# A change to a kernel

A Trainium2 kernel in Tile. Each change is traced through the code before it is run; then its result is given, and at the end why.

## The inputs

From the reference program:

~~~python
D_MODEL = 1024
BATCH = 1
SEQ = 512
DEPTH = 1
N_META = 16
EPS = 1e-6
D_FF = 2816
MLA_HEADS = 8
MLA_Q_RANK = 256
MLA_KV_RANK = 128
MLA_NOPE = 64
MLA_ROPE = 32
MLA_V = 64
ROPE_THETA = 10000.0
Q_BLOCK = 128
GDN_HEADS = 8
GDN_DK = 64
GDN_DV = 64
CONV_K = 4
CHUNK = 64
SPLITS = (MLA_Q_RANK, MLA_KV_RANK, MLA_ROPE,
          GDN_HEADS * GDN_DK, GDN_HEADS * GDN_DK, GDN_HEADS * GDN_DV,
          GDN_HEADS, GDN_HEADS, GDN_HEADS * GDN_DV,
          D_MODEL, D_MODEL)
D_IN = sum(SPLITS)
GDN_CONV_CH = 2 * GDN_HEADS * GDN_DK + GDN_HEADS * GDN_DV
HEAD_DIM = 64
D_MIX = D_MODEL
A_HEADS = D_MIX // 2 // HEAD_DIM
A_KV = A_HEADS // 4
B_HEADS = D_MIX // 2 // HEAD_DIM
B_KV = B_HEADS // 4
D_A = A_HEADS * HEAD_DIM
D_B = B_HEADS * HEAD_DIM
KV_A = A_KV * HEAD_DIM
KV_B = B_KV * HEAD_DIM
N_HEADS_TOTAL = A_HEADS + B_HEADS
SWA_WINDOW = 128
ATTN_BLOCK = 128
CMP_LEN = 32
CMP_STRIDE = 16
CMP_HIDDEN = 256
SEL_LEN = 64
SEL_TOPK = 16
NSA_WINDOW = 512
NSA_Q_CHUNK = 32
def setup_inputs(seed=0):
    out = dict(first_inputs(seed))
    for name, value in second_inputs(seed + 1).items():
        if name != "x":
            out[name + "_2"] = value
    return out
def setup_inputs(seed=0):
    import zlib
    import numpy as np
    out = dict(_drawn_inputs(seed))
    spreads = {}
    factors = {'ffn1_norm': 5.821,
     'mix_norm': 4.563,
     'q_norm': 8.0,
     'kv_norm': 8.0,
     'gdn_norm': 7.908,
     'ffn2_norm': 7.483,
     'final_norm': 2.902,
     'b_ada_2': 8.0,
     'norm_gain_2': 5.818,
     'b_nsa_gate_2': 8.0,
     'q_gain_a_2': 8.0,
     'k_gain_a_2': 8.0,
     'sinks_2': 49.783,
     'q_gain_b_2': 8.0,
     'k_gain_cmp_2': 8.0,
     'k_gain_sel_2': 8.0,
     'k_gain_win_2': 8.0,
     'cmp_pos_k_2': 8.0,
     'cmp_pos_v_2': 3.282,
     'w_cmp_k1_2': 5.766,
     'w_cmp_k2_2': 5.322,
     'rel_bias_2': 4.322}
    for name, (base, spread) in spreads.items():
        noise = np.random.default_rng([zlib.crc32(name.encode()), seed]).standard_normal(out[name].shape)
        drawn = base * np.exp(spread * noise) if base else spread * noise
        out[name] = __import__('jax').numpy.asarray(drawn.astype(out[name].dtype))
    for name, factor in factors.items():
        out[name] = (out[name] * factor).astype(out[name].dtype)
    return out
~~~

## The kernel

This version passes the check below. Parts that the changes do not touch are left out, as marked.

~~~python
import math
from contextlib import ExitStack
from itertools import chain
import numpy as np
import concourse.bass as bass
import concourse.tile as tile
from concourse import mybir
F32 = mybir.dt.float32
F32R = mybir.dt.float32r
U8 = mybir.dt.uint8
AF = mybir.ActivationFunctionType
ALU = mybir.AluOpType
AX = mybir.AxisListType
PSUM = bass.MemoryType.PSUM
DRAM = bass.MemoryType.DRAM
NM = 16
S = 512
NT = S + NM
D = 1024
KD = 8
FF = 2816
KF = FF // 128
HF = KF // 2
EPS = 1e-6
BIG = 1e30
XB = [(NM + 128 * i, 128) for i in range(4)]
MB = (0, NM)
HALVES = [(0, 264), (264, 264)]
FULL = [(0, 512)]
BA_C, Q_C, K_C, V_C, CQ_C, CKV_C, Z_C, GM_C, GG_C = "ba", "q", "k", "v", "cq", "ckv", "z", "gm", "gg"
WIN_ORDER = ["k0", "k1", "k2", "k3", "q0", "q1", "q2", "q3", "v0", "v1", "v2", "v3", "cq0", "cq1", "ckv", "ba",
             "z0", "z1", "z2", "z3"] + [f"gm{i}" for i in range(8)] + [f"gg{i}" for i in range(8)]
def _cols(w, m):
    k = w.shape[0] // 128
    n = w.shape[1] // 128
    return np.ascontiguousarray(w.reshape(k, 128, n, 128).transpose(2, 1, 0, 3))
def _vec(v):
    return np.ascontiguousarray(v.reshape(-1, 128).T)
class Pack:
    def __init__(self):
        self.parts, self.at, self.n = [], {}, 0
    def add(self, name, a):
        a = np.asarray(a, np.float32).reshape(128, -1)
        self.at[name] = (self.n, a.shape[1])
        self.parts.append(a)
        self.n += a.shape[1]
    def get(self):
        return np.ascontiguousarray(np.concatenate(self.parts, 1))
def _t5_bucket(n):
    n = np.maximum(n, 0)
    nf = np.maximum(n, 1).astype(np.float32)
    large = 16 + (np.log(nf / np.float32(16)) / np.float32(math.log(8.0)) * np.float32(16)).astype(np.int32)
    return np.where(n < 16, n, np.minimum(large, 31))
# ... lines 54 to 72 left out
    cm = np.zeros((128, NT), np.float32)
# ... lines 74 to 98 left out
    for lv in range(7):
# ... lines 100 to 105 left out
def prep(inp):
# ... lines 107 to 119 left out
    blocks = []
# ... lines 121 to 137 left out
    names = ["qa", "ka", "va", "za", "qb", "kc", "vc", "ks", "vs", "kw", "vw", "zb", "gb"]
    seg = {n: w[:, o[i]:o[i + 1]] for i, n in enumerate(names)}
    a["w2t"] = np.ascontiguousarray(np.concatenate([seg[n] for n in ["qa", "ka", "va", "ks", "vs", "qb", "kw", "vw", "gb"]], 1)
                                    .reshape(KD, 128, 512 * 3 + 280))
# ... lines 142 to 163 left out
    cat = {}
    for i, c in enumerate(packs):
        a[f"cst{i}"] = c.get()
        cat.update(c.at)
    a["msk"] = masks
    return a, v.at, cat
def weave(main, side=(), rate=1.0):
    side, due = iter(side), 0.0
    for _ in main:
        due += rate
        while due >= 1:
            next(side, None)
            due -= 1
    for _ in side:
        pass
def body(tc, A, out, VAT, CAT, tap=lambda name, ap: None):
    nc = tc.nc
    V, SC, G, T, SY = nc.vector, nc.scalar, nc.gpsimd, nc.tensor, nc.sync
    es = ExitStack()
    def pool(name, bufs=1, side="left", st=es, **k):
        return st.enter_context(tc.tile_pool(name=name, bufs=bufs, side=side, **k))
    def scope():
        st = ExitStack()
        es.callback(st.close)
        return st
    const = pool("const")
    psum = pool("psum", 1, space=PSUM)
# ... lines 191 to 194 left out
    def col(t, at, n, j=None):
        o, w = at[n]
        return t[:, o:o + w] if j is None else t[:, o + j:o + j + 1]
    cst = const.tile([128, A["cst0"].shape[1]], F32, name="cst")
    vec = const.tile([128, A["vec"].shape[1]], F32, name="vec")
    C = lambda n: col(cst, CAT, n)
    W = lambda n, j=None: col(vec, VAT, n, j)
# ... lines 202 to 204 left out
    hT = hp.tile([128, KD, NT], F32, name="hT")
    SY.dma_start(out=vec, in_=A["vec"])
    turn = {}
    ALL = "01234567"
    def bank(group=ALL):
        i = turn.get(group, 0)
        turn[group] = i + 1
        b = group[i % len(group)]
        return psum.tile([128, 512], F32, tag="b" + b, name="b" + b)
    feed, fed = [], []
    def split_weights(src, shape):
        n = int(np.prod(shape[1:]))
        raw = wp.tile([128, 1024], F32, tag="wraw", name="wraw", bufs=4)
        hi = wp.tile([128, 1024], F32R, tag="whi", name="whi", bufs=2)
        lo = wp.tile([128, 1024], F32R, tag="wlo", name="wlo", bufs=2)
        if len(shape) == 3:
            v3 = lambda t: t[:, :n].rearrange("p (a b) -> p a b", a=shape[1])
        else:
            v3 = lambda t: t[:, :n]
        SY.dma_start(out=v3(raw), in_=src)
        SC.activation(hi[:, :n], raw[:, :n], AF.Copy)
        V.tensor_sub(lo[:, :n], raw[:, :n], hi[:, :n].bitcast(F32))
        return v3(hi), v3(lo)
    AHEAD = 1
    def prefetch(n):
        while feed and len(fed) < n:
            fed.append(split_weights(*feed.pop(0)))
    def next_w():
        prefetch(AHEAD + 1)
        return fed.pop(0)
    def feed_block(src, K, step=8):
        for o in range(0, K, step):
            n = min(step, K - o)
            feed.append((src[:, o:o + n], (128, n, 128)))
    def split_x(hi, lo, src, scale=None):
        if scale is None:
            SC.activation(hi, src, AF.Copy)
            V.tensor_sub(lo, src, hi.bitcast(F32))
        else:
            SC.activation(hi, src, AF.Copy, scale=scale)
            V.scalar_tensor_tensor(lo, src, scale, hi.bitcast(F32), op0=ALU.mult, op1=ALU.subtract)
    def mm3(ps, wh, wl, xh, xl, start, stop):
        T.matmul(ps, lhsT=wh, rhs=xh, start=start, stop=False)
        T.matmul(ps, lhsT=wh, rhs=xl, start=False, stop=False)
        T.matmul(ps, lhsT=wl, rhs=xh, start=False, stop=stop)
    def mm_steps(banks, K, xh, xl, halves):
        k = 0
        while k < K:
            wh, wl = next_w()
            n = wh.shape[1]
            for kk in range(n):
                c = k + kk
                for b, (o, m) in zip(banks, halves):
                    T.matmul(b[:, :m], lhsT=wh[:, kk], rhs=xh[:, c, o:o + m], start=c == 0, stop=False)
                for b, (o, m) in zip(banks, halves):
                    T.matmul(b[:, :m], lhsT=wh[:, kk], rhs=xl[:, c, o:o + m], start=False, stop=False)
                for b, (o, m) in zip(banks, halves):
                    T.matmul(b[:, :m], lhsT=wl[:, kk], rhs=xh[:, c, o:o + m], start=False, stop=c == K - 1)
                if kk % 2:
                    yield
            k += n
    def mm_block(*args):
        for _ in mm_steps(*args):
            pass
    def rpow(dst, src):
        G.tensor_tensor(out=dst, in0=src, in1=C("mhalf")[0:src.shape[0], 0:src.shape[1]], op=ALU.pow)
    def token_rsqrt(acc, blocks, nfeat, name, grp=ALL):
        p = bank(grp)
        for j, (o, n) in enumerate(blocks):
            T.matmul(p[:n, j:j + 1], lhsT=acc[:, o:o + n], rhs=ones[:, 0:1], start=True, stop=True)
        nb = len(blocks)
        v = sm.tile([128, 8], F32, tag="tv", name="tv")
        r = sm.tile([128, 8], F32, tag=name, name=name, bufs=1)
        if nb > 4:
            V.memset(v[:, 4:5], 1.0)
            V.tensor_scalar(v[:NM, 4:5], p[:NM, 4:5], 1.0 / nfeat, EPS, op0=ALU.mult, op1=ALU.add)
        V.tensor_scalar(v[:, 0:4], p[:, 0:4], 1.0 / nfeat, EPS, op0=ALU.mult, op1=ALU.add)
        rpow(r[:, :nb], v[:, :nb])
        return r
    def rows(dst, r, meta, grp=ALL):
        dg = sm.tile([128, 4, 128], F32, tag="diag", name="diag", bufs=1)
        V.tensor_tensor(out=dg, in0=ident.unsqueeze(1).to_broadcast([128, 4, 128]),
                        in1=r[:, 0:4].unsqueeze(2).to_broadcast([128, 4, 128]), op=ALU.mult)
        p = bank(grp)
        T.matmul(p, lhsT=ones, rhs=dg.rearrange("p a b -> p (a b)"), start=True, stop=True)
        o = NM if meta else 0
        SC.activation(dst[:, o:o + S], p, AF.Copy)
        if meta:
            d2 = sm.tile([NM, NM], F32, tag="diag2", name="diag2", bufs=1)
            V.tensor_scalar(d2, ident[:NM, :NM], r[:NM, 4:5], None, op0=ALU.mult)
            p2 = bank(grp)
            T.matmul(p2[:, :NM], lhsT=ones[:NM, :], rhs=d2, start=True, stop=True)
            SC.activation(dst[:, 0:NM], p2[:, :NM], AF.Copy)
    def add_square(acc, src, first, tp):
        if first:
            SC.activation(acc, src, AF.Square)
        else:
            q = tp.tile([128, src.shape[1]], F32, tag="sq", name="sq", bufs=2)
            SC.activation(q, src, AF.Square)
            V.tensor_add(acc, acc, q)
    def feed_ffn(n):
        for hf in range(2):
            for m in range(HF):
                for q in range(2):
                    feed_block(A["wgu" + n][hf * HF + m, q], KD, 8 if feed else 4)
            for m in range(KD):
                feed_block(A["wdn" + n][m, :, hf * HF:(hf + 1) * HF], HF)
    feed_ffn("1")
    for i in range(len(WIN_ORDER)):
        feed_block(A["win"][i], KD)
    def ffn(h, n_tok, o0, halves, R, xh, xl, scales, done, step=None):
        with ExitStack() as st:
            gp = pool("ffn_g", st=st)
            tp = pool("ffn_t", 2, st=st)
            gh = gp.tile([128, HF, n_tok], F32R, name="gh")
            gl = gp.tile([128, HF, n_tok], F32R, name="gl")
            for hf in range(2):
                late = None
                for m in range(HF):
                    pg = [bank() for _ in halves]
                    mm_block(pg, KD, xh, xl, halves)
                    if late:
                        scales()
                        late()
                    pu = [bank() for _ in halves]
                    mm_block(pu, KD, xh, xl, halves)
                    def gated(m=m, pg=pg, pu=pu):
                        g = tp.tile([128, n_tok], F32, tag="g", name="g")
                        u = tp.tile([128, n_tok], F32, tag="u", name="u")
                        t = tp.tile([128, n_tok], F32, tag="t", name="t")
                        for b, (o, w) in zip(pg, halves):
                            V.tensor_mul(g[:, o:o + w], b[:, :w], R[:, o:o + w])
                        SC.activation(t, g, AF.Tanh, scale=0.5)
                        for b, (o, w) in zip(pu, halves):
                            V.tensor_mul(u[:, o:o + w], b[:, :w], R[:, o:o + w])
                        V.scalar_tensor_tensor(g, t, 1.0, g, op0=ALU.add, op1=ALU.mult)
                        V.tensor_mul(u, u, g)
                        split_x(gh[:, m], gl[:, m], u)
                    late = gated if hf == m == 0 else gated()
                    if step:
                        step()
                for m in range(KD):
                    pd = [bank() for _ in halves]
                    mm_block(pd, HF, gh, gl, halves)
                    for b, (o, w) in zip(pd, halves):
                        hs = h[:, m, o0 + o:o0 + o + w]
                        V.scalar_tensor_tensor(hs, b[:, :w], 0.25, hs, op0=ALU.mult, op1=ALU.add)
                    if hf == 1:
                        done(m, tp)
    R = big.tile([128, NT], F32, name="R")
    accq = big.tile([128, NT], F32, name="accq")
    xst = scope()
    xp = pool("xg", side="right", st=xst)
    xh = xp.tile([128, KD, NT], F32R, name="xh")
    xl = xp.tile([128, KD, NT], F32R, name="xl")
    warm = sm.tile([128, 8], F32, tag="tv", name="warm")
    V.memset(warm, 0.0)
    SC.activation(warm, warm, AF.Tanh)
    for k0, n in ((0, 1), (1, 1), (2, 2), (4, 2), (6, 2)):
        SY.dma_start(out=hT[:, k0:k0 + n], in_=A["xT"][:, k0:k0 + n])
        if k0 in (0, 2):
            prefetch(1 + k0 // 2)
        for k in range(k0, k0 + n):
            split_x(xh[:, k], xl[:, k], hT[:, k], W("ffn1_norm", k))
    SY.dma_start(out=cst, in_=A["cst0"])
    def scales1():
        for k in range(KD):
            add_square(accq, hT[:, k], k == 0, sm)
        rows(R, token_rsqrt(accq, XB + [MB], D, "r1", "67"), True, "67")
    def next1(m, tp):
        add_square(accq, hT[:, m], m == 0, tp)
    ffn(hT, NT, 0, HALVES, R, xh, xl, scales1, next1)
    R2 = big.tile([128, NT], F32, name="R2")
    hD = dram.tile([128, KD, S], F32, name="hD")
    for m in range(KD):
        split_x(xh[:, m], xl[:, m], hT[:, m], W("mix_norm", m))
        SY.dma_start(out=hD[:, m], in_=hT[:, m, NM:])
    tap("h1", hT)
    if tap("stop1", None):
        return es.close()
    hst.close()
    bD = dram.tile([16, 128 * 384], F32, name="bD")
    def distances():
        with ExitStack() as st:
            tp = pool("bias", 1, side="right", st=st)
            c5 = tp.tile([128, A["cst3"].shape[1]], F32, name="c5")
            SY.dma_start(out=c5, in_=A["cst3"])
            rel = tp.tile([32, 16], F32, name="rel")
            SC.dma_start(out=rel, in_=A["rel"])
            bv = tp.tile([16, 768], F32, name="bv")
            for a in range(2):
                p = bank()
                T.matmul(p[:16, 0:384], lhsT=rel, rhs=col(c5, CAT, "t5")[:32, a * 384:a * 384 + 384], start=True, stop=True)
                V.tensor_add(bv[:, a * 384:a * 384 + 384], p[:16, 0:384], col(c5, CAT, "t5m")[:16, a * 384:a * 384 + 384])
            for a in range(2):
                SC.dma_start(out=bD[8 * a:8 * a + 8].rearrange("h (r c) -> h r c", r=128),
                             in_=bv[8 * a:8 * a + 8, a * 384:a * 384 + 384].unsqueeze(1).to_broadcast([8, 128, 384]))
# ... lines 402 to 412 left out
    zs = kp.tile([128, 4, S], F32, name="zs")
    og = kp.tile([128, 4, S], F32, name="og")
    thD = dram.tile([128, 16, S], F32, name="thD")
    kp = pool("keep", st=mst)
    qh = kp.tile([128, 2, S], F32R, name="qh")
    ql = kp.tile([128, 2, S], F32R, name="ql")
    ch = kp.tile([128, NT], F32R, name="ch")
    cl = kp.tile([128, NT], F32R, name="cl")
    krope = kp.tile([128, NT], F32, name="krope")
    cm = kp.tile([128, A["cst2"].shape[1]], F32, name="cm")
    SY.dma_start(out=cm, in_=A["cst2"])
    CM = lambda n: col(cm, CAT, n)
    s2p = pool("s2", st=s2st)
    s2 = s2p.tile([128, 12, NT], F32, name="s2")
    msk = s2p.tile([128, 7, 2, 128], U8, name="msk")
    ba = s2p.tile([16, NT], F32, name="ba")
    gtp = pool("gate_t", 2, side="right", st=ost)
    cq = gtp.tile([128, 2, S], F32, name="cq", bufs=1)
    ckv = gtp.tile([128, NT], F32, name="ckv", bufs=1)
    def win(name, banks, tp, cin):
        key = name.rstrip("0123456789")
        j = int(name[len(key):] or 0)
        halves = HALVES if key in ("q", "k", "v", "ba", "ckv") else [(NM, S)]
        pp = [bank(banks) for _ in halves]
        yield from mm_steps(pp, KD, xh, xl, halves)
        if name == WIN_ORDER[0]:
            rows(R2, token_rsqrt(accq, XB + [MB], D, "r2"), True)
        if name == WIN_ORDER[1]:
            distances()
        if key in ("q", "k", "v"):
            i = {"q": 0, "k": 4, "v": 8}[key] + j
            for p, (o, w) in zip(pp, HALVES):
                V.tensor_mul(cin[:, 3 + o:3 + o + w], p[:, :w], R2[:, o:o + w])
            y = tp.tile([128, NT], F32, tag="cy", name="cy")
            V.tensor_scalar(y, cin[:, 0:NT], W("conv", 4 * i), None, op0=ALU.mult)
            for tpn in range(1, 4):
                V.scalar_tensor_tensor(y, cin[:, tpn:tpn + NT], W("conv", 4 * i + tpn), y, op0=ALU.mult, op1=ALU.add)
            t = tp.tile([128, NT], F32, tag="ct", name="ct")
            SC.activation(t, y, AF.Tanh, scale=0.5)
            V.scalar_tensor_tensor(s2[:, i], t, 1.0, y, op0=ALU.add, op1=ALU.mult)
        elif key == "ba":
            for p, (o, w) in zip(pp, HALVES):
                V.tensor_mul(ba[:, o:o + w], p[0:16, :w], R2[0:16, o:o + w])
                V.tensor_mul(krope[64:128, o:o + w], p[64:128, :w], R2[64:128, o:o + w])
        elif key == "ckv":
            for p, (o, w) in zip(pp, HALVES):
                V.tensor_mul(ckv[:, o:o + w], p[:, :w], R2[:, o:o + w])
        elif key == "cq":
            V.tensor_mul(cq[:, j], pp[0], R2[:, NM:])
        elif key == "z":
            zr = gtp.tile([128, S], F32, tag="gr", name="zr", bufs=3)
            V.tensor_mul(zr, pp[0], R2[:, NM:])
            t = gtp.tile([128, S], F32, tag="gt", name="zt")
            SC.activation(t, zr, AF.Tanh, scale=0.5)
            V.scalar_tensor_tensor(zs[:, j], t, 1.0, zr, op0=ALU.add, op1=ALU.mult)
            G.tensor_scalar(zs[:, j], zs[:, j], W("gdn_norm", 0), 0.5, op0=ALU.mult, op1=ALU.mult)
        else:
            gr = gtp.tile([128, S], F32, tag="gr", name="gr", bufs=3)
            V.tensor_mul(gr, pp[0], R2[:, NM:])
            SC.activation(gr, gr, AF.Tanh, scale=0.5)
            SY.dma_start(out=thD[:, j + (8 if key == "gg" else 0)], in_=gr)
    N_FIRST = 16
    with ExitStack() as st:
        tp = pool("conv_t", 2, side="right", st=st)
        cins = [tp.tile([128, NT + 3], F32, name=f"cin{i}", bufs=1) for i in range(3)]
        for c in cins:
            V.memset(c[:, 0:3], 0.0)
        for lv in range(7):
            mf = gtp.tile([128, 2, 128], F32, tag="gt", name="mf")
            SY.dma_start(out=mf, in_=A["msk"][:, lv])
            G.tensor_copy(msk[:, lv], mf)
        for bi, name in enumerate(WIN_ORDER[:N_FIRST]):
            for _ in win(name, ALL, tp, cins[bi % 3]):
                pass
    bc4 = lambda ap, n=4: ap.unsqueeze(1).to_broadcast([ap.shape[0], n, ap.shape[1]])
    hb = lambda ap, n=64: ap.unsqueeze(2).to_broadcast([ap.shape[0], ap.shape[1], n])
    v3 = lambda ap, n: ap.rearrange("p (a b) -> p a b", a=n)
    bk = {"side": "4567", "tree": ("2", "3")}
    def latent():
        grp = bk["side"]
        aq = sm.tile([128, NT], F32, tag="sq", name="aq", bufs=2)
        SC.activation(aq[:, :S], cq[:, 0], AF.Square)
        aq2 = sm.tile([128, NT], F32, tag="sq", name="aq2", bufs=2)
        SC.activation(aq2[:, :S], cq[:, 1], AF.Square)
        V.tensor_add(aq[:, :S], aq[:, :S], aq2[:, :S])
        yield
        rq = token_rsqrt(aq, [(128 * i, 128) for i in range(4)], 256, "rq", grp)
        akv = sm.tile([128, NT], F32, tag="sq", name="akv", bufs=2)
        SC.activation(akv, ckv, AF.Square)
        yield
        rkv = token_rsqrt(akv, XB + [MB], 128, "rkv", grp)
        V.tensor_mul(krope[64:128], krope[64:128], CM("tabk")[64:128])
        kr = gtp.tile([128, NT], F32, tag="gt", name="kr")
# ... lines 506 to 509 left out
        rw = gtp.tile([128, NT], F32, tag="gr", name="rw", bufs=3)
        rows(rw, rq, False, grp)
        yield
        for k in range(2):
# ... lines 514 to 516 left out
        rw = gtp.tile([128, NT], F32, tag="gr", name="rw2", bufs=3)
        rows(rw, rkv, True, grp)
        yield
        V.tensor_mul(ckv, ckv, rw)
# ... lines 521 to 523 left out
    tpa = pool("gdn_a", 1, st=s2st)
    pools = {False: tpa}
    cg = gp.tile([128, A["cst1"].shape[1]], F32, name="cg")
    SY.dma_start(out=cg, in_=A["cst1"])
    CG = lambda n: col(cg, CAT, n)
    beta = gp.tile([128, 5, 8], F32, name="beta")
    sa = gp.tile([128, 5, 8], F32, name="sa")
    e1 = gp.tile([128, 5, 8], F32, name="e1")
    e2 = gp.tile([128, 5, 8], F32, name="e2")
    se = gp.tile([128, 5, 8], F32, name="se")
    ea = gp.tile([128, 8], F32, name="ea")
    gg = gp.tile([128, 5, 8], F32, name="gg")
    gs = gp.tile([128, 128], F32, name="gs")
    ge = gp.tile([128, 128], F32, name="ge")
    egl = gp.tile([128, 4, 4], F32, name="egl")
    be = gp.tile([128, 5, 8], F32, name="be")
    nb = gp.tile([128, 5, 8], F32, name="nb")
    hbeta = gp.tile([128, 5, 8], F32, name="hbeta")
# ... lines 542 to 544 left out
    def rates():
        p = bank(bk["side"])
        V.memset(p[:, 0:80], 0.0)
        for j, (o, n) in enumerate(XB + [MB]):
            T.transpose(p[:n, j * 16:j * 16 + 16], ba[:, o:o + n], ident[:16, :16])
        pv = v3(p[:, 0:80], 5)
# ... lines 551 to 594 left out
    TREE = ("NTt", "Tm", "U", "AT", "dt", "p1s", "on", "us", "wT")
    def tl(nm, bufs=1, meta=False):
        if meta:
            return tpa.tile([NM, 4 * NM], F32, tag=nm + "m", name=nm, bufs=bufs)
        return pools[nm in TREE].tile([128, 512], F32, tag=nm, name=nm, bufs=bufs)
    lvb = lambda q, i: bank(bk["tree"][q][i % len(bk["tree"][q])])
    def chunk_inputs(b, d):
        o, n = (XB + [MB])[b]
        meta = b == 4
        mul = lambda dst, src, f: V.tensor_tensor(out=v3(dst[:n], 8), in0=v3(src[:n], 8), in1=hb(f), op=ALU.mult)
        mulg = lambda dst, src, f: G.tensor_tensor(out=v3(dst[:n], 8), in0=v3(src[:n], 8), in1=hb(f), op=ALU.mult)
        ss = tpa.tile([128, 24], F32, tag="ss", name="ss", bufs=2)
        rs = tpa.tile([128, 24], F32, tag="rs", name="rs", bufs=2)
# ... lines 608 to 652 left out
        for nm, src, bufs in todo:
# ... lines 654 to 661 left out
    def tree_inputs(b, d, qs=(0, 1)):
# ... lines 663 to 665 left out
        sl = lambda t, i: t[:n, i * n:i * n + n]
        mk = lambda lv, tr: bc4(msk[:n, lv, tr, :n])
        for nm in ("NT", "T", "U", "AT"):
            d.setdefault(nm, [None, None])
        for q in qs:
            heads = list(range(q, 8, 2))
            p = bank(bk["side"])
            for i, h in enumerate(heads):
                T.matmul(sl(p, i), lhsT=gg[:n, b, h:h + 1].to_broadcast([n, n]), rhs=CG("tri")[:n, :n], start=True, stop=True)
            yield
# ... lines 676 to 711 left out
        for lv in range(1, levels):
# ... lines 713 to 750 left out
    def scan(b, d):
# ... lines 752 to 776 left out
        if b != 3:
# ... lines 778 to 781 left out
            new = tpa.tile([128, 4, 64], F32, tag="St", name="St", bufs=2)
# ... lines 783 to 791 left out
        ss = tpa.tile([128, 24], F32, tag="ss", name="sso", bufs=2)
        rs = tpa.tile([128, 24], F32, tag="rs", name="rso", bufs=2)
# ... lines 794 to 816 left out
    D_ = {b: {} for b in (4, 0, 1, 2, 3)}
    side = chain(latent(), rates(), chunk_inputs(4, D_[4]), tree_inputs(4, D_[4]), tree(4, D_[4]), scan(4, D_[4]), chunk_inputs(0, D_[0]))
    weave(chain(*[win(n, "01", None, None) for n in WIN_ORDER[N_FIRST:]]), side, 0.7)
    ost.close()
    xst.close()
# ... lines 822 to 839 left out
    QB, SB, TB, OB = "01", "234", "56", "7"
# ... lines 841 to 843 left out
    Vt = mp.tile([128, 5, 512], F32, name="Vt")
    NK = 4
    Kh = [tq.tile([128, NT], F32R, name=f"Kh{i}", bufs=1) for i in range(NK)]
    Kl = [tq.tile([128, NT], F32R, name=f"Kl{i}", bufs=1) for i in range(NK)]
# ... lines 848 to 851 left out
    wvh, wvl = next_w()
    for j, (o, n) in enumerate(XB + [MB]):
        p = bank(ALL)
        mm3(p[:n], ch[:, o:o + n], cl[:, o:o + n], wvh, wvl, True, True)
        (V.tensor_copy if j % 2 else SC.copy)(Vt[:n, j], p[:n])
    wm, Q = [None], {}
    def project(h):
# ... lines 859 to 866 left out
        q = tq.tile([128, S], F32, tag="q", name="q")
        V.scalar_tensor_tensor(q, p, -(96.0 ** -0.5), CM("tabk")[:, NM:], op0=ALU.mult, op1=ALU.mult)
        Q[h] = tq.tile([128, S], F32R, tag="Qh", name="Qh"), tq.tile([128, S], F32R, tag="Ql", name="Ql")
# ... lines 870 to 877 left out
    def scores(hp, d):
        d["pn"] = []
        for h in (2 * hp, 2 * hp + 1):
            i3 = h % NK
            Qh, Ql = Q.pop(h)
            pn = mp.tile([128, 4, NT], F32, tag="pn", name="pn", bufs=4)
            d["pn"].append(pn)
            for i in (3, 2, 1, 0):
                nk = NM + 128 * (i + 1)
                parts = [(0, nk)] if nk <= 512 else [(0, 264), (264, 264)]
                mx = sm.tile([128, 4], F32, tag="mx", name="mx", bufs=6)
                for n_, (o, w) in enumerate(parts):
                    p = bank(SB)
                    mm3(p[:, :w], Qh[:, i * 128:i * 128 + 128], Ql[:, i * 128:i * 128 + 128],
# ... lines 892 to 903 left out
    def outputs(hp, d):
# ... lines 905 to 908 left out
        for par in range(2):
# ... lines 910 to 912 left out
            t = mp.tile([NM, S], F32, tag=f"M{par}", name="Mt", bufs=1)
            SC.activation(t, pm[:NM], AF.Copy)
            Mt.append(t)
            yield
        late = []
        for js in ((0,), (1,), (2, 3)):
            Pt = []
            for par in range(2):
# ... lines 921 to 926 left out
                t = mp.tile([128, o], F32, tag=f"P{js[0]}{par}", name="Pt", bufs=1)
# ... lines 928 to 932 left out
                yield
                if late and par == 0:
                    late.pop()()
                    yield
            def weighted(js=js, Pt=Pt):
                if js[0] == 0:
                    for par in range(2):
                        T.matmul(po[rs[par]], lhsT=Vt[:NM, 4, vs[par]], rhs=Mt[par], start=True, stop=False)
                o = 0
                for j in js:
                    for par in range(2):
                        T.matmul(po[rs[par], j * 128:], lhsT=Vt[:, j, vs[par]], rhs=Pt[par][:, o:o + S - j * 128], start=False, stop=j == 3)
                    o += S - j * 128
            late.append(weighted)
        late.pop()()
        yield
        SC.activation(om[:, hp], po, AF.Copy)
# ... lines 950 to 959 left out
    ogh, ogl = m1.tile([128, 4, S], F32R, name="ogh"), m1.tile([128, 4, S], F32R, name="ogl")
    yg = m1.tile([128, KD, S], F32, name="yg")
    def merge_gdn():
        for j in range(4):
            split_x(ogh[:, j], ogl[:, j], og[:, j])
        yield
        for m in range(KD):
            SY.dma_start(out=yg[:, m], in_=thD[:, 8 + m])
        for m in range(KD):
            p = bank("01")
            yield from mm_steps([p], 4, ogh, ogl, FULL)
            V.scalar_tensor_tensor(yg[:, m], yg[:, m], 1.0, p, op0=ALU.add, op1=ALU.mult)
# ... lines 972 to 978 left out
    xh = x2p.tile([128, KD, S], F32R, name="xh2")
    xl = x2p.tile([128, KD, S], F32R, name="xl2")
    h2p = pool("h2", side="right", st=h2st)
    h2 = h2p.tile([128, KD, S], F32, name="h2")
    with ExitStack() as st:
        tp = pool("merge", 1, st=st)
        omh, oml = tp.tile([128, 4, S], F32R, name="omh"), tp.tile([128, 4, S], F32R, name="oml")
        mh, ml = tp.tile([128, KD, S], F32R, name="mh"), tp.tile([128, KD, S], F32R, name="ml")
        for j in range(4):
            split_x(omh[:, j], oml[:, j], om[:, j])
        for m in range(KD):
            ta = tp.tile([128, S], F32, tag="ta", name="ta", bufs=2)
            SY.dma_start(out=ta, in_=thD[:, m])
            p = bank()
            mm_block([p], 4, omh, oml, FULL)
# ... lines 994 to 996 left out
        for m in range(KD):
            SY.dma_start(out=h2[:, m], in_=hD[:, m])
        for m in range(KD):
            p = bank()
            mm_block([p], KD, mh, ml, FULL)
            V.scalar_tensor_tensor(h2[:, m], p, 0.5, h2[:, m], op0=ALU.mult, op1=ALU.add)
            add_square(accq[:, :S], h2[:, m], m == 0, sm)
            split_x(xh[:, m], xl[:, m], h2[:, m], W("ffn2_norm", m))
    m1st.close()
    gst.close()
    XS = [(128 * i, 128) for i in range(4)]
    def scales2():
        rows(R, token_rsqrt(accq, XS, D, "r3", "67"), False, "67")
    tap("h2", h2)
    if tap("stop5", None):
        return es.close()
    ast = scope()
    apl = pool("ada", side="right", st=ast)
    madd = apl.tile([128, 3, 1024], F32, name="madd")
    csil = apl.tile([128, 8], F32, name="csil")
# ... lines 1017 to 1020 left out
    def ada_step():
        if not ada_todo:
            return
        k, q = ada_todo.pop(0)
        raw = apl.tile([128, 1024], F32, tag="wada", name="wada", bufs=2)
        SY.dma_start(out=raw, in_=A["wada"][k, :, q * 1024:(q + 1) * 1024])
        if k == 0:
            V.tensor_scalar(madd[:, q], raw, csil[:, 0:1], None, op0=ALU.mult)
        else:
            V.scalar_tensor_tensor(madd[:, q], raw, csil[:, k:k + 1], madd[:, q], op0=ALU.mult, op1=ALU.add)
    accx = accq[:, :S]
    accf = R2[:, :S]
    def next2(m, tp):
        add_square(accx, h2[:, m], m == 0, tp)
        q = tp.tile([128, S], F32, tag="sq", name="sqf", bufs=2)
        SC.activation(q, h2[:, m], AF.Square, scale=W("final_norm", m))
        if m == 0:
            V.tensor_copy(accf, q)
        else:
            V.tensor_add(accf, accf, q)
# ... lines 1041 to 1053 left out
    def step2():
        ada_step()
        if len(ada_todo) > 20:
            ada_step()
# ... lines 1058 to 1062 left out
    mod = bp.tile([128, 24], F32, name="mod")
# ... lines 1064 to 1068 left out
    g2 = bp.tile([128, 8], F32, name="g2")
    V.scalar_tensor_tensor(g2, mod[:, 8:16], 1.0, W("ng2"), op0=ALU.add, op1=ALU.mult)
    V.tensor_mul(g2, g2, W("final_norm"))
    hgate = bp.tile([128, 8], F32, name="hgate")
    V.tensor_scalar(hgate, mod[:, 16:24], 0.5, None, op0=ALU.mult)
    p = bank()
    for j, (o, n) in enumerate(XS):
        T.matmul(p[:, j:j + 1], lhsT=accx[:, o:o + n], rhs=ones[:, 0:1], start=True, stop=True)
        T.matmul(p[:, 4 + j:5 + j], lhsT=accf[:, o:o + n], rhs=ones[:, 0:1], start=True, stop=True)
    ssv = bp.tile([128, 8], F32, name="ssv")
    rf = bp.tile([128, 8], F32, name="rf")
# ... lines 1080 to 1086 left out
    V.tensor_mul(rf[:, 4:8], ssv[:, 4:8], rf[:, 0:4])
    rows(R, rf[:, 4:8], False)
    for m in range(KD):
        a = sm.tile([128, NT], F32, tag="sq", name="hm", bufs=2)[:, :S]
        V.scalar_tensor_tensor(a, h2[:, m], g2[:, m:m + 1], R[:, :S], op0=ALU.mult, op1=ALU.mult)
        SC.activation(xh[:, m], a, AF.Identity, bias=mod[:, m:m + 1])
        V.scalar_tensor_tensor(xl[:, m], a, mod[:, m:m + 1], xh[:, m].bitcast(F32), op0=ALU.add, op1=ALU.subtract)
    rows(R2, rf[:, 0:4], False)
    xD = dram.tile([128, KD, S], F32, name="xD")
    for m in range(KD):
        V.scalar_tensor_tensor(h2[:, m], h2[:, m], W("final_norm", m), R2[:, :S], op0=ALU.mult, op1=ALU.mult)
        SY.dma_start(out=xD[:, m], in_=h2[:, m])
    tap("hhh", xh.bitcast(F32)); tap("hhl", xl.bitcast(F32))
    if tap("stop7", None):
        return es.close()
    h2st.close()
    KAh, KAl, KWh, KWl, KSh, KSl = ([bp.tile([128, n], F32R, name=f"{nm}{g}") for g in range(2)] for nm, n in
                                    (("KAh", S), ("KAl", S), ("KWh", S), ("KWl", S), ("KSh", S + 32), ("KSl", S + 32)))
    VT = {nm: bp.tile([128, 4, 128], F32, name=nm) for nm in ("va", "vs", "vw")}
    qan = bp.tile([128, 4, 512], F32, name="qan")
    qbn = bp.tile([128, 4, 512], F32, name="qbn")
    zz = bp.tile([128, 8, S], F32, name="zz")
    GB = bp.tile([128, 4, 24], F32, name="GB")
    VC = [bp.tile([128, 4, 64], F32, name=f"vc{g}") for g in range(2)]
    for t in VC:
        G.memset(t, 0.0)
    qga = bp.tile([128, 2], F32, name="qga")
    V.tensor_scalar(qga[:, 0:1], W("q_gain_a_2", 0), -0.125, None, op0=ALU.mult)
    V.tensor_scalar(qga[:, 1:2], W("q_gain_b_2", 0), -0.125, None, op0=ALU.mult)
    nsink = bp.tile([128, 8], F32, name="nsink")
    V.tensor_scalar(nsink, W("sinks_2"), -1.0, None, op0=ALU.mult)
    PG, TG = "0123", "4567"
    with ExitStack() as st:
        tp = pool("pr_t", 2, st=st)
        def tok_group(n):
            pp = [bank(PG) for _ in range(4)]
            for k2 in range(4):
                wh, wl = next_w()
                for kk in range(2):
                    k = 2 * k2 + kk
                    for tb in range(4):
                        t = slice(tb * 128, tb * 128 + 128)
                        T.matmul(pp[tb][:, :n], lhsT=xh[:, k, t], rhs=wh[:, kk], start=k == 0, stop=False)
                        T.matmul(pp[tb][:, :n], lhsT=xh[:, k, t], rhs=wl[:, kk], start=False, stop=False)
                        T.matmul(pp[tb][:, :n], lhsT=xl[:, k, t], rhs=wh[:, kk], start=False, stop=k == 7)
            return pp
        def head_norm(ps, n):
            sq = tp.tile([128, 512], F32, tag="hsq", name="hsq")
            r = tp.tile([128, 16], F32, tag="hr", name="hr", bufs=4)
            o = 0
            for p in ps:
                w = p.shape[1]
                SC.activation(sq[:, o:o + w], p, AF.Square)
                o += w
            V.reduce_sum(r[:, 0:n], v3(sq[:, :o], n), axis=AX.X)
            V.tensor_scalar(r[:, 0:n], r[:, 0:n], 1.0 / 64, EPS, op0=ALU.mult, op1=ALU.add)
            rpow(r[:, 8:8 + n], r[:, 0:n])
            return r[:, 8:8 + n]
        def key_norm(pp, o, r_of, dst_h, dst_l, off, gain):
            kns = []
            for tb in range(4):
                kn = tp.tile([128, 2, 2, 64], F32, tag="knd", name="knd", bufs=4)
                src = v3(pp[tb][:, o:o + 128], 2).unsqueeze(2).to_broadcast([128, 2, 2, 64])
                V.tensor_tensor(out=kn, in0=src, in1=r_of[tb].unsqueeze(2).unsqueeze(3).to_broadcast([128, 2, 2, 64]), op=ALU.mult)
                kns.append(kn)
            for g in range(2):
                p = bank(TG)
                for tb in range(4):
                    T.transpose(p[:, tb * 128:tb * 128 + 128], kns[tb][:, g].rearrange("p a b -> p (a b)"), ident)
                split_x(dst_h[g][:, off:off + S], dst_l[g][:, off:off + S], p, gain)
# ... lines 1157 to 1183 left out
        for i in range(10):
            p = bank(PG)
            mm_block([p], KD, xh, xl, FULL)
            if i < 2:
                kt = tp.tile([128, S], F32, tag="kt", name="kt")
                SC.activation(kt, p, AF.Copy)
                k2 = tp.tile([128, 2, S], F32, tag="kc2", name="kc2")
                V.memset(k2[64:128, :, S - 1:S], 0.0)
                for g in range(2):
                    SY.dma_start(out=k2[0:64, g], in_=kt[64 * g:64 * g + 64])
                    SY.dma_start(out=k2[64:128, g, 0:S - 1], in_=kt[64 * g:64 * g + 64, 1:S])
                kc2.append(k2)
            else:
                t = tp.tile([128, S], F32, tag="zt", name="zt")
                SC.activation(t, p, AF.Tanh, scale=0.5)
                V.scalar_tensor_tensor(zz[:, i - 2], t, 1.0, p, op0=ALU.add, op1=ALU.mult)
        for ci, nm in enumerate("kv"):
            w2 = tp.tile([128, 2, 64], F32, tag="wc2", name="wc2")
            SC.dma_start(out=w2, in_=A["wc2" + nm])
            fl = tp.tile([128, 16, 2, 32], F32, tag="fl", name="fl", bufs=1)
# ... lines 1204 to 1211 left out
            fh = tp.tile([128, 1024], F32R, tag="fh", name="fh", bufs=1)
            fo = tp.tile([128, 1024], F32R, tag="fo", name="fo", bufs=1)
# ... lines 1214 to 1223 left out
            hd = tp.tile([64, 256], F32, tag="hd", name="hd")
# ... lines 1225 to 1229 left out
            hT_ = tp.tile([128, 128], F32, tag="hdT", name="hdT")
# ... lines 1231 to 1238 left out
            else:
                sq = tp.tile([64, 64], F32, tag="csq", name="csq")
                r = tp.tile([64, 4], F32, tag="cr", name="cr")
# ... lines 1242 to 1244 left out
                kd = tp.tile([64, 2, 64], F32, tag="kd", name="kd")
# ... lines 1246 to 1258 left out
    yt = yp.tile([128, 8, S], F32, name="yt")
    def skew(h):
        return bD[h, 0:128 * 383].rearrange("(t c) -> t c", t=128)[:, 0:256]
    SG, RG, OG = "0123", "45", "67"
    with ExitStack() as st:
        tp = pool("at_t", 1, st=st)
        rs = [slice(64 * par, 64 * par + 64) for par in range(2)]
        def normalise(pn, i, cols, r, f):
            V.reciprocal(r, r)
            G.tensor_scalar(pn[:, i, cols], pn[:, i, cols], r, f, op0=ALU.mult, op1=ALU.mult)
        def evacuate(par, dst, src):
            if par:
                SC.activation(dst, src, AF.Copy)
            else:
                V.tensor_copy(dst, src)
        def queries(qn, hp):
            p = bank(RG)
            for tb in range(4):
                T.transpose(p[:, tb * 128:tb * 128 + 128], qn[:, tb, hp * 128:hp * 128 + 128], ident)
            return p
        shared = {}
        def queries_a(hp):
            p = queries(qan, hp)
            qh = tp.tile([128, S], F32R, tag="qs", name="qh", bufs=4)
            ql = tp.tile([128, S], F32R, tag="qs", name="ql", bufs=4)
            split_x(qh, ql, p, qga[:, 0:1])
            shared[hp] = qh, ql
        def queries_b(hp):
            p = queries(qbn, hp)
            qs = []
            for par in range(2):
                q = tp.tile([128, S], F32R, tag="qs", name="qs", bufs=4)
                hi, lo = rs[par], rs[1 - par]
                SC.activation(q[hi], p[hi], AF.Copy, scale=qga[hi, 1:2])
                V.scalar_tensor_tensor(q[lo], p[hi], qga[hi, 1:2], q[hi].bitcast(F32), op0=ALU.mult, op1=ALU.subtract)
                qs.append(q)
            shared[4 + hp] = qs
        def scores_a(hp, d):
            g = hp // 2
            ba_ = []
            for par in range(2):
                t = tp.tile([128, 256], F32, tag=f"ba{par}", name="ba_", bufs=2)
# ... lines 1301 to 1304 left out
            for par in range(2):
# ... lines 1306 to 1309 left out
                pn = tp.tile([128, 4, 512], F32, tag="pn", name="pna", bufs=4)
                mx = tp.tile([128, 8], F32, tag="mx", name="mxa", bufs=4)
# ... lines 1312 to 1325 left out
        def outputs_a(hp, d):
# ... lines 1327 to 1329 left out
            for part in (pair[:4], pair[4:]):
                Pt = []
                for par in range(2):
# ... lines 1333 to 1336 left out
                    t = tp.tile([128, 512], F32, tag=f"P0{par}", name="Pa", bufs=1)
# ... lines 1338 to 1348 left out
        bias = [tp.tile([128, 512], F32, name=f"bias{i}") for i in range(4)]
# ... lines 1350 to 1352 left out
        def scores_b(hp, br, d):
# ... lines 1354 to 1360 left out
            for par in range(2):
# ... lines 1362 to 1366 left out
                pn = tp.tile([128, 4, 512], F32, tag="pn", name="pnb", bufs=4)
                mx = tp.tile([128, 8, 4], F32, tag="mxb", name="mxb", bufs=4)
                d["pn"].append(pn)
                if br == 0:
                    pc = tp.tile([128, 4, 32], F32, tag="pc", name="pc", bufs=4)
# ... lines 1372 to 1399 left out
        def outputs_b(hp, br, d):
            g = hp // 2
            if br == 0:
# ... lines 1403 to 1406 left out
                pct = tp.tile([128, 256], F32, tag="pct", name="pct", bufs=2)
# ... lines 1408 to 1412 left out
            for js in ((0,), (1,), (2, 3)):
                Pt = []
                for par in range(2):
# ... lines 1416 to 1421 left out
                    t = tp.tile([128, o], F32, tag=f"P{js[0]}{par}", name="Pb", bufs=1)
# ... lines 1423 to 1428 left out
                def late_pv(js=js, Pt=Pt):
                    if br == 0 and js[0] == 0:
                        for i in range(4):
                            for par in range(2):
                                T.matmul(po[rs[par], i * 128:i * 128 + 128], lhsT=VC[g][:, i], rhs=pct[:, par * 128:par * 128 + 128],
                                         start=i == 0, stop=False)
                    o = 0
                    for j in js:
                        for par in range(2):
                            T.matmul(po[rs[par], j * 128:], lhsT=vt[:, j, g * 64:g * 64 + 64], rhs=Pt[par][:, o:o + S - j * 128],
                                     start=False, stop=br == 1 and j == 3)
                        o += S - j * 128
# ... lines 1441 to 1458 left out
    with ExitStack() as st:
        op = pool("out", 2, st=st)
        yh, yl = op.tile([128, KD, S], F32R, name="yh", bufs=1), op.tile([128, KD, S], F32R, name="yl", bufs=1)
        for m in range(KD):
            split_x(yh[:, m], yl[:, m], yt[:, m])
        for m in range(KD):
            xt = op.tile([128, S], F32, tag="xt", name="xt", bufs=3)
# ... lines 1466 to 1471 left out
def kernel(**inputs):
# ... lines 1473 to 1476 left out
    feeds, A = {}, {}
    for name, a in arrays.items():
        key = f"in_{name}_dram"
        feeds[key] = np.ascontiguousarray(a)
        A[name] = nc.dram_tensor(key, a.shape, mybir.dt.from_np(a.dtype), kind="ExternalInput").ap()
    out = nc.dram_tensor("out_0_dram", (KD, 128, S), F32, kind="ExternalOutput").ap()
# ... lines 1483 to 1487 left out
~~~

## The check

Each version is built for the chip and then run in the instruction-level simulator with its race detector on. The run must end, and the outputs must be finite and agree with the reference within bounds. A version can fail by a data race, a semaphore race, a deadlock, NaN or inf, wrong values, a read of memory that it has not written, or a refusal by the build. The simulator fills memory that was never written with NaN and refuses most reads of bytes that still belong to an earlier tile. Tile gives a tile its slot at its first write; tiles of one tag take their slots in the order in which the code first writes them, while other ready work may be reordered; a deadlock over slots is found when the kernel is built. The race detector takes semaphore waits and drains, with what follows from them, as order. Queue order serves between TensorE's matmuls and transposes, except in the row-tile case below; on another engine it does not order a compute instruction's write after an earlier compute instruction's read, whatever the distance. It also counts as data races, when nothing orders them, two engines on one PSUM bank and 32-partition quadrant, reads included; two matmuls from different row tiles of one tiling mode into one bank and quadrant; and two Pool instructions in which different Q7 cores both read or both write the same 16 partitions, the cores being counted from each operand's start partition. A wait on an engine's compute instruction covers its earlier compute instructions. Most reads of SBUF or PSUM bytes last written under another tensor's name are refused, padding included.

## Change 1, to the kernel above

~~~diff
--- before.py
+++ after.py
@@ -324,7 +324,7 @@
                     pg = [bank() for _ in halves]
                     mm_block(pg, KD, xh, xl, halves)
                     if late:
-                        scales()
+                        next(sc, None)
                         late()
                     pu = [bank() for _ in halves]
                     mm_block(pu, KD, xh, xl, halves)
@@ -340,7 +340,11 @@
                         V.scalar_tensor_tensor(g, t, 1.0, g, op0=ALU.add, op1=ALU.mult)
                         V.tensor_mul(u, u, g)
                         split_x(gh[:, m], gl[:, m], u)
-                    late = gated if hf == m == 0 else gated()
+                    if hf == m == 0:
+                        sc, late = scales(), gated
+                        next(sc)
+                    else:
+                        late = gated()
                     if step:
                         step()
                 for m in range(KD):
@@ -370,7 +374,9 @@
     def scales1():
         for k in range(KD):
             add_square(accq, hT[:, k], k == 0, sm)
-        rows(R, token_rsqrt(accq, XB + [MB], D, "r1", "67"), True, "67")
+        r = token_rsqrt(accq, XB + [MB], D, "r1", "6")
+        yield
+        rows(R, r, True, "7")
     def next1(m, tp):
         add_square(accq, hT[:, m], m == 0, tp)
     ffn(hT, NT, 0, HALVES, R, xh, xl, scales1, next1)
@@ -420,7 +426,6 @@
     cl = kp.tile([128, NT], F32R, name="cl")
     krope = kp.tile([128, NT], F32, name="krope")
     cm = kp.tile([128, A["cst2"].shape[1]], F32, name="cm")
-    SY.dma_start(out=cm, in_=A["cst2"])
     CM = lambda n: col(cm, CAT, n)
     s2p = pool("s2", st=s2st)
     s2 = s2p.tile([128, 12, NT], F32, name="s2")
@@ -435,10 +440,7 @@
         halves = HALVES if key in ("q", "k", "v", "ba", "ckv") else [(NM, S)]
         pp = [bank(banks) for _ in halves]
         yield from mm_steps(pp, KD, xh, xl, halves)
-        if name == WIN_ORDER[0]:
-            rows(R2, token_rsqrt(accq, XB + [MB], D, "r2"), True)
-        if name == WIN_ORDER[1]:
-            distances()
+        yield True
         if key in ("q", "k", "v"):
             i = {"q": 0, "k": 4, "v": 8}[key] + j
             for p, (o, w) in zip(pp, HALVES):
@@ -477,13 +479,27 @@
         cins = [tp.tile([128, NT + 3], F32, name=f"cin{i}", bufs=1) for i in range(3)]
         for c in cins:
             V.memset(c[:, 0:3], 0.0)
-        for lv in range(7):
+        def mask(lv):
             mf = gtp.tile([128, 2, 128], F32, tag="gt", name="mf")
             SY.dma_start(out=mf, in_=A["msk"][:, lv])
             G.tensor_copy(msk[:, lv], mf)
-        for bi, name in enumerate(WIN_ORDER[:N_FIRST]):
-            for _ in win(name, ALL, tp, cins[bi % 3]):
-                pass
+        turn[ALL] = 0
+        blocks = [win(name, ALL, tp, cins[bi % 3]) for bi, name in enumerate(WIN_ORDER[:N_FIRST])]
+        for bi, b in enumerate(blocks):
+            any(b)
+            if bi == 0:
+                r2 = token_rsqrt(accq, XB + [MB], D, "r2", "6")
+                continue
+            if bi == 1:
+                rows(R2, r2, True, "7")
+                any(blocks[0])
+            any(b)
+            if bi < 8:
+                mask(bi - 1)
+            if bi == 8:
+                SY.dma_start(out=cm, in_=A["cst2"])
+            if bi == 10:
+                distances()
     bc4 = lambda ap, n=4: ap.unsqueeze(1).to_broadcast([ap.shape[0], n, ap.shape[1]])
     hb = lambda ap, n=64: ap.unsqueeze(2).to_broadcast([ap.shape[0], ap.shape[1], n])
     v3 = lambda ap, n: ap.rearrange("p (a b) -> p a b", a=n)
@@ -1006,7 +1022,9 @@
     gst.close()
     XS = [(128 * i, 128) for i in range(4)]
     def scales2():
-        rows(R, token_rsqrt(accq, XS, D, "r3", "67"), False, "67")
+        r = token_rsqrt(accq, XS, D, "r3", "6")
+        yield
+        rows(R, r, False, "7")
     tap("h2", h2)
     if tap("stop5", None):
         return es.close()
~~~

### Trace

1. The diff, hunk by hunk.
 - ffn, late path: `scales()` becomes `next(sc, None)` after the m=1 gate matmuls.
 - ffn, tail of m=0: `sc, late = scales(), gated` and `next(sc)`; the first half of the scales is now emitted before the m=1 gate matmuls.
 - scales1: a generator; `token_rsqrt` on group "6" (tag b6), `rows` on group "7" (tag b7).
 - cm: its DMA leaves the declaration point.
 - win: the calls to `rows(R2, ...)` and `distances()` leave; `yield True` sits between matmuls and evacuation.
 - conv loop: `mask(lv)`, `turn[ALL] = 0`, a list of generators, r2 on b6, R2 rows on b7, masks at bi 1..7, cm at bi 8, distances at bi 10.
 - scales2: a generator; b6 and then b7.

2. First ffn, banks by hand. No printed `bank()` call precedes it, so turn[ALL] is 0. With HALVES there are two banks per product. At m=0, pg = b0,b1 and pu = b2,b3. `next(sc)` emits the squares and `token_rsqrt` on b6. At m=1, pg = b4,b5; `next(sc, None)` emits `rows` on b7, and `p2 = bank(grp)` is b7 again, written after the Copy that reads `p`. Then `late()` reads b0..b3, and pu takes b6,b7, whose earlier tiles have readers that need nothing later. No tile waits on itself. The SBUF tile `r` has its own tag "r1" and lives across the yield.

3. Python control. `gated()` returns None, so `late` is truthy only at m=1 of hf=0; `sc` is set by then. `next(sc, None)` absorbs the end of the generator. Both scales functions contain a yield, so both are generators. Closed.

4. Conv loop, first trips. `mm_steps` yields None, so `any(b)` stops exactly at `yield True`, with matmuls emitted and nothing evacuated. The reset gives k0 b0,b1; then r2 on b6. bi=1: k1 on b2,b3; `rows(R2, r2, True, "7")`; `any(blocks[0])` evacuates b0,b1 into cins[0]; `any(b)` evacuates b2,b3 into cins[1]. bi=2 takes b4,b5, and bi=3 takes b6,b7, already free to be released. Does R2 exist before its reads? Yes: `rows` writes 16..527 and, with meta, 0..15, before `any(blocks[0])`.

5. Masks, cm and distances. `if bi < 8: mask(bi - 1)` is reached for bi 1..7 (bi=0 continues), so lv 0..6, all seven. Each `mf` is written by its DMA and read by the Pool copy under its own name. The printed readers of msk are in `tree_inputs`, after the loop. cm is loaded at bi 8; the printed `CM` readers start in `latent`, emitted after the loop. distances opens and closes its right-side pool inside conv_t, nested as before, and its two banks are evacuated at once by `V.tensor_add`. It writes bD, whose printed reader `skew` comes far later.

6. Weave. `yield True` gives each of the 20 remaining blocks one more main step, so side work is spaced differently. Main stays on "01", side on "4567", the tree on "2" and "3". The new pause holds only pp on b0 or b1, which the side does not take. Tiles of "gr" and "gt" in win are allocated after that pause and consumed with no yield. Closed on the printed lines.

7. Second ffn: which banks does it start on? scales2 now asks for b6 before `late()` and b7 at `late()`. The old version also needed 6 and 7 free here, through group "67". So the state of turn[ALL] matters, and the diff removes ALL uses: `rows(R2, token_rsqrt(accq, XB + [MB], D, "r2"), True)` took three ALL banks (rsqrt, rows, meta rows). They now come from "6" and "7".

8. Count of ALL draws. First ffn: per hf, 11 × 4 + 8 × 2 = 60; twice gives 120, which is 0 mod 8, so `turn[ALL] = 0` changes nothing modulo 8. Conv loop: k, q, v are 12 blocks × 2 = 24; cq0 and cq1 give 2; ckv and ba give 4; total 30. distances adds 2, making 32. The Vt loop `p = bank(ALL)` adds 5. In merge, two loops of eight `bank()` add 16. Printed total 53, and 53 mod 8 = 5. Before the change the same sum was 56, which is 0: pg b0, pu b1, next pg b2, clear of 6 and 7.
 Other printed consumers in between use "01", QB, SB or bk groups. The second ffn call and parts of project, outputs and the set-up after the weave are left out; the printed sum is used.

9. Second ffn by hand with turn 5. The tokens are S = 512 and one bank holds 512 fp32, so one bank per product is the least use. m=0: pg = b5, pu = b6. Then `next(sc)` calls `token_rsqrt(accq, XS, D, "r3", "6")`, whose `p` has tag b6. The psum pool has one slot per tag (`pool("psum", 1, space=PSUM)`), so its first matmul needs the pu tile released.
 Who releases pu? Its last reader is `V.tensor_mul(u[:, o:o + w], b[:, :w], R[:, o:o + w])` inside `gated`, stored in `late` and emitted at m=1 after the rows. That instruction reads R, which is written by `rows(R, r, False, "7")`, which reads `r`, which `rpow` writes from `v`, which is read from the very b6 tile that waits.
 The cycle is: b6 of rsqrt waits for pu's reader; pu's reader waits for R; R waits for r; r waits for b6.

10. Can reordering break it? Tiles of one tag are first written in code order: pu's matmul precedes the rsqrt matmul, so the slot cannot go to rsqrt first. The dependence through R is a true read-after-write, not queue order. At m=1 pg takes b7, and `rows` on "7" wants that slot too; pg of m=1 is read by its own `gated()`, which also needs R. A second cycle, from the same cause. If the second ffn used two banks per product, m=0 would hold b5,b6 and b7,b0 and still include b6.

11. Could left-out draws shift the start? The old version requires X, X+1, X+2 clear of 6 and 7, so old X lies in 0..3, and the new start is three lower modulo 8: 5, 6, 7 or 0. Only an old X of 3 would be safe; the printed draws give old X = 0. A reset of the turn in a left-out line would also change this; none is printed.

12. Weighing. The loop rewrite, masks, cm, distances and the first ffn close on printed lines. The second ffn fails by the bank rotation: losing three ALL draws moves its pu onto b6, which scales2 needs before pu can be read. The cycle holds on every schedule and is found while slots are allocated at build, before any value is computed. The forecast is a deadlock over PSUM slots; the remaining doubt lies in the left-out lines.

Verdict before the run: it deadlocks (chance of passing: 13 in 100).

### Result

The version deadlocked.

~~~text
DeadlockException: Deadlock detected!
Tile b6_9797 (needed by I-9798, InstMatmult from kernel.py::274) is waiting for a slot of tag 'b6' (without tag= or offset=, a tile's tag is its name) of pool 'psum' (bufs=1); all of that tag's slots are held by b6_9766.
Tile b5_10055 (needed by I-10062, InstMatmult from kernel.py::258) is waiting for a slot of tag 'b5' (without tag= or offset=, a tile's tag is its name) of pool 'psum' (bufs=1); all of that tag's slots are held by b5_9735.
Tile whi_10088 (needed by I-10091, InstActivation from kernel.py::225) is waiting for a slot of tag 'whi' (without tag= or offset=, a tile's tag is its name) of pool 'weights' (bufs=2); all of that tag's slots are held by whi_10013, whi_10057.
Tile wraw_10237 (needed by I-10240, InstDMACopy from kernel.py::224) is waiting for a slot of tag 'wraw' (without tag= or offset=, a tile's tag is its name) of pool 'weights' (bufs=4); all of that tag's slots are held by wraw_10087, wraw_10131, wraw_10162, wraw_10206.
If the tiles on a line above must be live at the same time, raise bufs= for their tag or give some of them another tag.
  line 1501, in kernel: with tile.TileContext(nc) as tc:
~~~

## Trying a fix

Steps 8 and 9 found it: `b6_9797`, the `token_rsqrt` matmul at line 274, waits for `b6_9766`, the `pu` of m=0; `b5_9735` is its `pg`. The rotation must restart before the second `ffn`, as `turn[ALL] = 0` already does before the conv loop.

~~~diff
--- before.py
+++ after.py
@@ -1070,4 +1070,5 @@
     for m in range(KD):
         feed_block(A["wo2"][m], KD)
+    turn[ALL] = 0
     def step2():
         ada_step()
~~~

With one bank per product, m=0 takes b0 and b1, the rsqrt b6, the m=1 gate b2 and `rows` b7; `late()` then frees b0 and b1 before b6 and b7 come round. With two banks per product 6 and 7 also stay clear. No space is added. A left-out `bank()` between `step2` and the call could shift the start, and the deadlock may have hidden a race or wrong values; both look unlikely. Chance of passing: 90 in 100.

The patched version passed the check.

The run confirms that `turn[ALL] = 0` before `step2` cures the deadlock and that the check finds nothing behind it; the patched version was not run on a chip. No hunk of the change is given up; only the rotation's carry-over from the merge is. The first `ffn` still relies on starting at zero without a printed reset, so one there would guard it too. No hunk was tested alone.

## Why change 1 failed

The rule that decides: a tile waiting for its slot can be written only after the holder's readers have run, so those readers must not depend on the waiting tile. One slot per tag comes from `pool("psum", 1, space=PSUM)`, and the first-write order from the check's text. Before the change the printed draws summed to 56, so the second `ffn` started at 0, and that alignment kept the deferral clear of b6 and b7.

On a chip. The build stops while the instructions are being ordered, so no program exists and nothing reaches a chip.

The trace in hindsight. Step 9 decided it, on the count of steps 7 and 8, which stands on a recount. The second cycle of step 10, `rows` on b7 against the pg of m=1, also follows from the code; the message does not list it, and the patched version lacks it, since that pg is b2 there. Step 8 left open what the omitted lines draw; the holders in the message fit a start of 5, so any hidden draws cancelled modulo 8. One bank per product, assumed in step 9, fits as well.

To carry over. When a change adds, removes or moves `bank()` calls on a shared rotation, recount its draws up to each later place that relies on fixed banks being free, here the second `ffn` with its deferred reader and the scales on "6" and "7".
